# A change to a kernel

A Trainium2 kernel in raw Bass. Each change is traced through the code before it is run; then its result is given, and at the end why.

## The inputs

From the reference program:

~~~python
D_MODEL = 1024
BATCH = 1
SEQ = 512
DEPTH = 1
C_CONV = 512
CONV_WIDTH = 31
RW_HEADS = 8
RW_HEAD_DIM = 64
RW_WIDTH = RW_HEADS * RW_HEAD_DIM
LORA_W = 32
LORA_A = 32
LORA_G = 96
N_BRANCH = 2
PK_HEADS = 8
PK_DIM = 256
PK_HALF = PK_DIM // 2
N_KEYS = 128
N_EXPERTS = N_KEYS * N_KEYS
PK_TOPK = 16
EXPERT_BLOCK = 128
NORM_EPS = 1e-6
LN_EPS = 1e-5
GN_EPS = 64e-5
COL_CONV = 2 * C_CONV
COL_RKV = 3 * RW_WIDTH
COL_LORA = LORA_W + LORA_A + LORA_G
COL_GATE = N_BRANCH * D_MODEL
D_IN = COL_CONV + COL_RKV + COL_LORA + COL_GATE
kernel_name = 'hybrid_conv_rwkv7_peer_block'
_drawn_inputs = setup_inputs
def setup_inputs(seed: int = 0) -> dict:
    key = jax.random.key(seed)
    ks = jax.random.split(key, 40)
    f32 = jnp.float32
    L = DEPTH
    def nrm(k, shape, std):
        return jax.random.normal(k, shape, f32) * std
    def ones_noise(k, shape, base=1.0):
        return base + 0.05 * jax.random.normal(k, shape, f32)
    return {
        'x': jax.random.normal(ks[0], (BATCH, SEQ, D_MODEL), f32),
        'norm_mix_g': ones_noise(ks[1], (L, D_MODEL)),
        'w_in': nrm(ks[2], (L, D_MODEL, D_IN), D_MODEL ** -0.5),
        'conv_dw': nrm(ks[3], (L, CONV_WIDTH, C_CONV), CONV_WIDTH ** -0.5),
        'conv_dw_b': nrm(ks[4], (L, C_CONV), 0.02),
        'conv_ln_g': ones_noise(ks[5], (L, C_CONV)),
        'conv_ln_b': nrm(ks[6], (L, C_CONV), 0.02),
        'conv_pw': nrm(ks[7], (L, C_CONV, D_MODEL), C_CONV ** -0.5),
        'conv_pw_b': nrm(ks[8], (L, D_MODEL), 0.02),
        'rw_mu': jax.random.uniform(ks[9], (L, COL_RKV + COL_LORA), f32),
        'rw_w0': jax.random.uniform(ks[10], (L, RW_WIDTH), f32, -5.0, -1.0),
        'rw_w2': nrm(ks[11], (L, LORA_W, RW_WIDTH), 0.3 * LORA_W ** -0.5),
        'rw_a0': nrm(ks[12], (L, RW_WIDTH), 0.1),
        'rw_a2': nrm(ks[13], (L, LORA_A, RW_WIDTH), LORA_A ** -0.5),
        'rw_g2': nrm(ks[14], (L, LORA_G, RW_WIDTH), LORA_G ** -0.5),
        'rw_k_k': ones_noise(ks[15], (L, RW_WIDTH), 0.85),
        'rw_k_a': ones_noise(ks[16], (L, RW_WIDTH)),
        'rw_r_k': nrm(ks[17], (L, RW_HEADS, RW_HEAD_DIM), 0.1),
        'rw_gn_g': ones_noise(ks[18], (L, RW_WIDTH)),
        'rw_gn_b': nrm(ks[19], (L, RW_WIDTH), 0.02),
        'rw_w_o': nrm(ks[20], (L, RW_WIDTH, D_MODEL), RW_WIDTH ** -0.5),
        'w_out': nrm(ks[21], (L, D_MODEL, D_MODEL), D_MODEL ** -0.5),
        'norm_ffn_g': ones_noise(ks[22], (L, D_MODEL)),
        'peer_wq': nrm(ks[23], (L, D_MODEL, PK_HEADS * PK_DIM), D_MODEL ** -0.5),
        'peer_keys': nrm(ks[24], (L, PK_HEADS, 2, N_KEYS, PK_HALF), PK_HALF ** -0.5),
        'peer_u': nrm(ks[25], (L, N_EXPERTS, D_MODEL), D_MODEL ** -0.5),
        'peer_v': nrm(ks[26], (L, N_EXPERTS, D_MODEL), 0.25),
        'norm_f_g': ones_noise(ks[27], (D_MODEL,)),
    }
def setup_inputs(seed=0):
    import zlib
    import numpy as np
    out = dict(_drawn_inputs(seed))
    spreads = {}
    factors = {'conv_dw_b': 3.136,
     'conv_ln_b': 4.842,
     'conv_pw_b': 3.677,
     'rw_w2': 5.589,
     'rw_a0': 3.529,
     'rw_k_k': 12.095,
     'rw_gn_g': 3.119,
     'rw_gn_b': 15.329,
     'conv_ln_g': 3.101,
     'norm_ffn_g': 3.207}
    for name, (base, spread) in spreads.items():
        noise = np.random.default_rng([zlib.crc32(name.encode()), seed]).standard_normal(out[name].shape)
        drawn = base * np.exp(spread * noise) if base else spread * noise
        out[name] = __import__('jax').numpy.asarray(drawn.astype(out[name].dtype))
    for name, factor in factors.items():
        out[name] = (out[name] * factor).astype(out[name].dtype)
    return out
~~~

## The kernel

This version passes the check below. Parts that the changes do not touch are left out, as marked.

~~~python
from contextlib import ExitStack
import numpy as np
import concourse.bass as bass
from concourse import mybir
F32 = mybir.dt.float32
F32R = mybir.dt.float32r
U32 = mybir.dt.uint32
U16 = mybir.dt.uint16
ALU = mybir.AluOpType
ACT = mybir.ActivationFunctionType
AX = mybir.AxisListType
P = 128
D, T = 1024, 512
DC = D // P
CB = 512 // P
TAPS = 31
HEADS, HD = 8, 64
CHUNK = 64
TT = T // P
LW, LA, LG = 32, 32, 96
PKH, TOPK, NK = 8, 16, 128
NORM_EPS, LN_EPS, GN_EPS = 1e-6, 1e-5, 64e-5
C_ID, C_M1024, C_M512, C_HEAD1, C_CENTER, C_IOTA = range(6)
# ... lines 24 to 40 left out
G = 4
PRE = 2
NG = NK // G
DT = TT - 1
TD = DT * P
T_W = 32
NTB = TD // T_W
WI = TD // (2 * T_W)
NPRE = PRE * NG
PRE_W = 4 * WI
PRE_T = NPRE - PRE_W
# ... lines 52 to 58 stand in the diff
    def at(name, kb, shape, dt=F32):
        return nc.alloc_sbuf_tensor_at(name, shape, dt, offset=16512 + int(kb * KB))
    cst = at("cst", 0, [P, NCONST, P])
    sml = at("sml", 3, [P, NSMALL, HD])
    sel = at("sel", 5.5, [P, CB, HEADS])
    omka = at("omka", 5.625, [P, CB])
    omu = at("omu", 5.6875, [P, 14])
    rst = at("rst", 6, [P, T])
    vec = at("vec", 8, [P, NVEC])
    h = at("h", 12, [P, DC, T])
# ... lines 69 to 141 left out
    keys = at("keys", 48, [P, 2 * PKH, NK])
    tv = at("tv", 56, [P, TT, 2, PKH, TOPK])
    ti = at("ti", 60, [P, TT, 2, PKH, TOPK], U32)
    scr = at("scr", 64, [P, TT, NK])
# ... lines 146 to 150 left out
    cand = at("cand", 125, [P, PKH, TOPK, TOPK])
    cscr = at("cscr", 133, [P, 2, TOPK * TOPK])
    oneh = at("oneh", 157, [P, 2, TOPK, TOPK, PKH], U16)
    best = at("best", 181, [P, TT, PKH, TOPK])
    ci = at("ci", 167, [P, TT, PKH, TOPK], U32)
    c1 = at("c1", 169, [P, 2, P], U32)
    cw = at("cw", 170, [P, 2, TOPK, PKH], U16)
    iow = at("iow", 170.5, [P, TOPK, PKH], U16)
    tiw = at("tiw", 171, [P, 2, TOPK, PKH], U16)
# ... lines 160 to 169 stand in the diff
    vraw = at("vraw", 44, [P, G, D])
    vH = at("vH", 60, [P, G, D], F32R)
    vL = at("vL", 76, [P, G, D], F32R)
    ge = at("ge", 183, [P, 2, TD])
    aH = at("aH", 125, [P, G, TD], F32R)
# ... lines 175 to 181 stand in the diff
    identr = at("identr", 11, [P, P], F32R)
    ring = [at(f"ring{k}", o, [P, D]) for k, o in enumerate(RING)]
    spd = at("spd", 186.25, [P, SR])
    spg = at("spg", 186.3125, [P, SR])
    spa = at("spa", 186.375, [P, SR])
    ssq = at("ssq", 186.5, [P, TT])
    rtok = at("rtok", 11.5, [P, TT])
    rsf = at("rsf", 186.5625, [P, TT])
    gfb = at("gfb", 36, [P, D])
    yo = at("yo", 12, [P, TT, D])
    sqj = at("sqj", 28, [P, D])
    def C(i):
        return cst[:, i, :]
# ... lines 195 to 197 left out
    def bc1(a, n):
        return a.unsqueeze(2).broadcast_to([P, a.shape[1], n, a.shape[2]])
    def bc2(a, n):
        return a.unsqueeze(3).broadcast_to([P, a.shape[1], a.shape[2], n])
    def bc(col, n):
        return col.unsqueeze(2).broadcast_to([P, col.shape[1], n])
    def small(i):
        return sml[:, i, :].unsqueeze(1).unsqueeze(1).broadcast_to([P, 2, CB, HD])
# ... lines 206 to 234 left out
    with ExitStack() as ctx:
        def sem(name):
            return ctx.enter_context(nc.semaphore(name))
        units = [ctx.enter_context(nc.psum_tensor(f"unit{i}", [P, 2, 512], F32)) for i in range(4)]
        bank = [units[i // 2][:, i % 2, :] for i in range(8)]
        filled = [sem(f"bank{i}_filled") for i in range(8)]
        taken = [sem(f"bank{i}_taken") for i in range(8)]
        turn = {}
        fills, takes = [0] * 8, [0] * 8
        s_cst, s_lora, s_small, s_keys = (sem(n) for n in
                                          ["cst_loaded", "lora_loaded", "small_loaded", "keys_loaded"])
        s_x = [sem(f"x{i}_loaded") for i in range(4)]
        s_first, inverse4, rs_spread = sem("first_loaded"), sem("inverse4"), sem("rs_spread")
        sum_grown = sem("sum_grown")
        w_loaded = [sem(f"w{i}_loaded") for i in range(WRAW)]
        wh_ready, wl_ready = sem("wh_ready"), sem("wl_ready")
        wloh_ready, wlol_ready = sem("wloh_ready"), sem("wlol_ready")
        dve_order, pool_order = sem("dve_order"), sem("pool_order")
        h_new, h_high, h_split = sem("h_new"), sem("h_high"), sem("h_split")
        sq_ready = sem("sq_ready")
        xg_high, xg_split = sem("xg_high"), sem("xg_split")
        zero_ready, idle_ready = sem("zero_ready"), sem("idle_ready")
        lerp_part, lora_part, lora_ready = (sem(n) for n in [
            "lerp_part", "lora_part", "lora_ready"])
        kk_squared, kk_root, knorm_ready = sem("kk_squared"), sem("kk_root"), sem("knorm_ready")
        cum_ready, exps_ready, affine_ready, rr_ready = (sem(n) for n in [
            "cum_ready", "exps_ready", "affine_ready", "rr_ready"])
        rk_ready, feats_ready, bonus_ready = (sem(n) for n in [
            "rk_ready", "feats_ready", "bonus_ready"])
        masked = sem("masked")
        ysq_ready, gdev_ready, o_high, o_ready = (sem(n) for n in ["ysq_ready", "gdev_ready", "o_high", "o_ready"])
        conv_out, cy_sq, cdev_ready, cy_scaled, cy_act, cy_swish, cy_high, cy_ready = (sem(n) for n in [
            "conv_out", "cy_sq", "cdev_ready", "cy_scaled", "cy_act", "cy_swish", "cy_high", "cy_ready"])
        gate_stored = [sem(f"gate{i}_stored") for i in range(2)]
# ... lines 269 to 276 stand in the diff
        wst_stored = [sem(f"wst{i}_stored") for i in range(2)]
        u_loaded = [sem(f"u{i}_loaded") for i in range(G)]
        v_loaded = [sem(f"v{i}_loaded") for i in range(G)]
        wg_loaded = [sem(f"wg{i}_loaded") for i in range(2)]
        uh_ready, ul_ready, scores_done, gelu_ready = (sem(n) for n in [
            "uh_ready", "ul_ready", "scores_done", "gelu_ready"])
        act_ready, ah_ready, al_ready = sem("act_ready"), sem("ah_ready"), sem("al_ready")
        vh_ready, unit_done, acc_begun, tile_done = (sem(n) for n in [
            "vh_ready", "unit_done", "acc_begun", "tile_done"])
# ... lines 286 to 295 left out
        def wait_low(eng, q, g):
            mine = [x for x in range(G) if (x in POOL_V) == (g in POOL_V)]
            eng.wait_ge(vl_pool if g in POOL_V else vl_dve, len(mine) * q + mine.index(g) + 1)
        def wait_filled(eng, name):
            eng.wait_ge(filled[turn[name][0]], turn[name][1])
        def wait_taken(eng, name):
            eng.wait_ge(taken[turn[name][0]], turn[name][2])
# ... lines 303 to 306 left out
        def ps(name):
            return bank[turn[name][0]]
# ... lines 309 to 311 left out
        def _(pe):
            def begin(name, b):
# ... lines 314 to 318 left out
                return bank[b]
# ... lines 320 to 356 left out
            def mean_square(name, b, total, nth):
                o = begin(name, b)
                pe.wait_ge(sum_grown, (nth + 1) * DC)
                mm(o[:, :], C(C_M1024), total[:, :]).then_inc(filled[b], 1)
            def piece(n, k0, k1):
                o = begin(f"w{n}", 6 + n % 2) if k0 == 0 else bank[6 + n % 2]
# ... lines 363 to 372 left out
            def idle(count, n):
                for _ in range(count):
                    mm(bank[7][:, 0:n], zeros[:, 0:P], zeros[:, 0:n])
# ... lines 376 to 380 left out
            for t in range(TT):
                last = mm(o[:, t:t + 1], rs[:, tile(t)], C(C_M1024)[:, 0:1], t == 0, t == TT - 1)
# ... lines 383 to 385 left out
            for t in range(TT):
                last = mm(bank[3][:, tile(t)], root4[:, t:t + 1].broadcast_to([P, P]), C(C_ID))
# ... lines 388 to 414 left out
            def to_channels(o, col):
                for i in range(CB):
                    for q in range(2):
                        hd = q * CB + i
                        last = mm(o[half(q), i * P:(i + 1) * P], col[:, hd:hd + 1].broadcast_to([P, HD]), C(C_ID))
# ... lines 420 to 432 left out
            def products(t, which):
# ... lines 434 to 444 left out
                if which == 2:
                    for k in range(2):
                        last = mm(u[:, k, 256:512], C(C_HEAD1), pk[:, 2 * k:2 * k + 2, :])
                    last.then_inc(fill_sem(f"rk{t}"), 1)
            def token_major(t):
                pe.wait_ge(feats_ready, t + 1)
                for parts in ((("nktT", nkt), ("vT", v_in[:, :, tile(t)])), (("beT", be), ("keT", ke))):
                    u = begin_unit(*[f"{name}{t}" for name, _ in parts])
                    for k, (name, src) in enumerate(parts):
                        for i in range(CB):
                            last = pe.transpose(u[:, k, i * P:(i + 1) * P], src[:, i, :], C(C_ID))
# ... lines 456 to 585 left out
            def centre(t):
                u = begin_unit(f"gc{t}")
                wait_taken(pe, f"SR{t}")
                mm(u[:, 0, :], C(C_CENTER), yt[:, :, tile(t)]).then_inc(fill_sem(f"gc{t}"), 1)
# ... lines 590 to 602 left out
            def conv_mean():
                u = begin_unit("cmean")
                pe.wait_ge(conv_out, CB)
                for i in range(CB):
                    last = mm(u[:, 0, :], C(C_M512), cy[:, i, :], i == 0, i == CB - 1)
                last.then_inc(fill_sem("cmean"), 1)
            def conv_square(n, k0, k1):
                u = begin_unit("cvar")
                def one(t, i):
                    pe.wait_ge(cy_sq, i + 1)
                    last = mm(u[:, 0, t:t + 1], csq[:, i, tile(t)], C(C_M512)[:, 0:1],
# ... lines 614 to 617 left out
            def conv_back():
                u = begin_unit("cdev")
                pe.wait_ge(cdev_ready, 1)
                for t in range(TT):
                    last = mm(u[:, 0, tile(t)], cdev[:, t:t + 1].broadcast_to([P, P]), C(C_ID))
# ... lines 623 to 763 left out
            for t in range(TT):
                last = mm(o[:, t:t + 1], rs2[:, tile(t)], C(C_ID)[:, 0:1], t == 0, t == TT - 1)
# ... lines 766 to 768 left out
            for k in range(2):
                o = begin(f"ht{k}", 6 + k)
                for c in range(DC // 2):
                    src = slice(c * P, (c + 1) * P)
                    mm(o[:, src], h2H[:, 4 * k + c, TD:], identr[:, :], c == 0, False)
                    last = mm(o[:, src], h2L[:, 4 * k + c, TD:], identr[:, :], False, c == DC // 2 - 1)
                last.then_inc(fill_sem(f"ht{k}"), 1)
            for k in range(2):
                o = begin(f"xs{k}", 3 * k)
                for c in range(DC // 2):
                    last = pe.transpose(o[:, c * P:(c + 1) * P], x1[:, 4 * k + c, TD:], C(C_ID))
                last.then_inc(fill_sem(f"xs{k}"), 1)
            def scores(n, s, quarter=None):
                for k in range(3 * DC) if quarter is None else range(6 * quarter, 6 * quarter + 6):
# ... lines 783 to 785 left out
                    if k == 2 * DC:
                        pe.wait_ge(ul_ready, n + 1)
# ... lines 788 to 790 left out
                    last = mm(bank[4 + s][:, 0:TD], u[:, s, c, :], x[:, c, 0:TD], k == 0, k == 3 * DC - 1)
# ... lines 792 to 795 left out
            with pe.Fori(0, PRE_T // 4 - 1) as i:
                for j in range(4):
                    scores(4 * i + j, j % 2)
            def across(name, b, src):
                o = begin(name, b)
                for t in range(DT):
                    last = pe.transpose(o[:, tile(t)], src(t), C(C_ID))
                last.then_inc(fill_sem(name), 1)
            pe.sem_inc(wmm_done, 4)
            scores(PRE_T - 4, 0)
            scores(PRE_T - 3, 1)
            scores(PRE_T - 2, 0)
            pe.wait_ge(ee_ready, 1)
            across("gtT", 2, lambda t: best[:, t].rearrange("p a b -> p (a b)"))
            pe.wait_ge(ee_picked, TT)
            across("e2T", 1, lambda t: ee[:, t, 1, :])
            across("e1T", 0, lambda t: ee[:, t, 0, :])
            scores(PRE_T - 1, 1)
            for b in range(8):
                pe.wait_ge(taken[b], takes[b])
            with pe.Fori(0, WI) as i:
# ... lines 817 to 823 stand in the diff
                        for k in range(4):
                            last = mm(o[:, k * P:(k + 1) * P], oh2[:, b, k, :], rh[:, b, k, :])
                        last.then_inc(wmm_done, 1)
                        scores(PRE_T + 4 * i + j, j % 2, b)
            pe.wait_ge(wst_ready, 2 + 16 * WI)
            for t in range(DT):
                for c in range(DC):
                    last = pe.matmul(acc[t][:, c // 4, (c % 4) * P:(c % 4 + 1) * P], x1[:, c, tile(t)], C(C_ID),
                                     start=c % 4 == 0, stop=False, is_transpose=True, skip_group_check=True)
            last.then_inc(acc_begun, 1)
            pe.sem_inc(unit_done, G)
            def unit(q, g, final=False):
                pe.wait_ge(al_ready, G * q + g + 3)
# ... lines 837 to 845 left out
            def group(q, more):
                for g in range(G):
                    unit(q, g, not more and g == G - 1)
                    if more and g % 2:
                        scores(NPRE + 2 * (q + 1) + g // 2, g // 2)
            scores(NPRE, 0)
            scores(NPRE + 1, 1)
            with pe.Fori(0, NG // 2 - 1) as i:
                group(2 * i, True)
                group(2 * i + 1, True)
            group(NG - 2, True)
            group(NG - 1, False)
        @block.sync
        def _(sp):
# ... lines 860 to 874 left out
            with sp.Fori(1, NW // WRAW) as i:
                for s in range(WRAW):
                    sp.wait_ge(wl_ready, WRAW * i + s - WRAW + 1)
                    sp.dma_start(wraw[:, s, :, :], wall[bass.ds(WRAW * i + s, 1)].rearrange(
                        "o p c n -> p (o c) n")).then_inc(w_loaded[s], 16)
            def load_u(row, slot):
                src = uT[row] if isinstance(row, int) else uT[bass.ds(row, 1)].rearrange("o p c n -> p (o c) n")
                sp.dma_start(uraw[:, slot, :, :], src).then_inc(u_loaded[slot], 16)
            def pre_row(i, j):
                return 2 * G * i + G * (j // 2) + j % 2
# ... lines 885 to 892 stand in the diff
                sp.wait_ge(gelu_ready, n + 3)
                dst = g_dram[n] if isinstance(n, int) else g_dram[bass.ds(n, 1)].rearrange("n p t -> p (n t)")
                sp.dma_start(dst, ge[:, s, :]).then_inc(g_stored[s], 16)
            wait_filled(sp, f"wo{DC - 1}")
            for j in range(4):
                load_u(pre_row(0, j), j)
            with sp.Fori(0, PRE_T // 4) as i:
                for j in range(4):
                    sp.wait_ge(ul_ready, 4 * i + j + 1)
# ... lines 902 to 904 left out
            for g in range(G):
                load_v(0, g)
            def beside_w(i, last):
                for j in range(4):
                    n = PRE_T + 4 * i + j
                    sp.wait_ge(ul_ready, n + 1)
                    load_u(G * (j // 2) + PRE + j % 2 if last else pre_row(PRE_T // 4 + i + 1, j), j)
                    if last and j == 3:
                        first_wg()
                    if j % 2:
# ... lines 915 to 929 stand in the diff
                beside_w(i, False)
            beside_w(WI - 1, True)
            for i in range(2):
                sp.wait_ge(wst_stored[i], 16 * NTB // 2)
                sp.wait_ge(g_stored[i], 16 * NPRE // 2)
            load_wg(1, 1)
            def group_loads(q, par, more):
                if more:
                    for s in range(2):
                        sp.wait_ge(ul_ready, NPRE + 2 * q + s + 1)
                        load_u(G * (q + 2) + PRE + s, 2 * par + s)
                for g in range(G):
                    if g == G - 1 and more:
                        sp.wait_ge(act_ready, G * q + 2 * G)
                        load_wg(q + 2, par)
                    wait_low(sp, q, g)
                    load_v(q + 1, g)
            with sp.Fori(0, NG // 2 - 1) as i:
                group_loads(2 * i, 0, True)
                group_loads(2 * i + 1, 1, True)
            group_loads(NG - 2, 0, False)
            sp.wait_ge(scores_done, NK)
# ... lines 952 to 958 left out
        def _(act):
            def fn(out, in_, f, **kw):
                return act.activation(out, in_, f, **kw)
# ... lines 962 to 969 left out
            def split_h(n):
# ... lines 971 to 975 left out
                fn(wH[:, n % WSPL, :, :], wraw[:, n % WRAW, :, :], ACT.Copy).then_inc(wh_ready, 1)
# ... lines 977 to 983 left out
            fn(wloH[:, :, :], wlo[:, :, :], ACT.Copy).then_inc(wloh_ready, 1)
# ... lines 985 to 989 left out
            for c in range(DC):
                act.wait_ge(h_new, c + 1)
                fn(hH[:, c, :], h[:, c, :], ACT.Copy).then_inc(h_high, 1)
            for name, dst, n, col in (("lora_a", lwa, LW + LA, 12), ("lora_b", lgs, LG, 13)):
                wait_filled(act, name)
                fn(dst[0:n, :], ps(name)[0:n, :], ACT.Copy, scale=omu[0:n, col:col + 1]).then_inc(lora_part, 1)
# ... lines 996 to 999 left out
            def decay_and_a(t):
# ... lines 1001 to 1008 left out
                for i in range(CB):
                    fn(kn[:, i, :], k_in[:, i, tile(t)], ACT.Copy, scale=vc("kk", i))
# ... lines 1011 to 1014 left out
            def r_scaled(t):
                if t:
                    wait_filled(act, f"rk{t - 1}")
                for i in range(CB):
                    last = fn(pk[:, i, :], r_in[:, i, tile(t)], ACT.Copy, scale=vc("rk", i))
# ... lines 1020 to 1025 left out
            for n in range(W_CONV):
                wait_filled(act, f"w{n}")
                dst = {"k": k_in, "r": r_in, "v": v_in}[KRV[n // CB]]
                fn(dst[:, n % CB, :], ps(f"w{n}")[:, :], ACT.Copy, scale=omu[:, n:n + 1]).then_inc(lerp_part, 1)
# ... lines 1030 to 1056 left out
            def token_copies(t):
                s = t % 2
                for k, (name, dst) in enumerate((("nktT", nm[s][:, :, 0:HD]), ("vT", v_tok[s][:, :, :]),
                                                 ("beT", bm[s][:, :, 0:HD]), ("keT", ke_tok[s][:, :, :]))):
                    wait_filled(act, f"{name}{t}")
                    fn(heads(dst), pu(f"{name}{t}")[:, k % 2, :].rearrange("p (c q n) -> p q c n", q=2, n=HD),
                       ACT.Copy).then_inc(take_sem(f"{name}{t}"), 1)
            def value_copies(a, b):
                for k, t in enumerate((a, b)):
                    wait_filled(act, f"MV{t}")
                    fn(nm[t % 2][:, :, HD:], pu(f"MV{t}")[:, k, :].rearrange("p (c n) -> p c n", n=HD),
                       ACT.Copy).then_inc(take_sem(f"MV{t}"), 1)
            def inverse_copies(lv, a, b):
                for i, t in enumerate((a, b)):
                    for k, (name, dst) in enumerate((("N", nn), ("NT", nt))):
# ... lines 1072 to 1075 left out
                        fn(dst[t % 2][:, :, :].rearrange("p (q c) n -> p q (c n)", q=2),
                           pu(f"{name}{lv}_{t}")[:, :, cols:cols + 256], ACT.Copy).then_inc(
                               take_sem(f"{name}{lv}_{t}"), 1)
            def solved_copy(t):
                wait_filled(act, f"WS{t}")
                fn(ws[t % 2][:, :, :].rearrange("p a b -> p (a b)"), pu(f"WS{t}")[:, :, :].rearrange("p a b -> p (a b)"),
                   ACT.Copy).then_inc(take_sem(f"WS{t}"), 1)
            def input_copies(t):
                wait_filled(act, f"Y{t}")
                fn(bst[t % 2][:, :, :, :].rearrange("p a b c -> p a (b c)"), pu(f"B{t}")[:, :, 0:256],
                   ACT.Copy).then_inc(take_sem(f"B{t}"), 1)
                wait_taken(act, f"rk{t}")
                fn(by_chunk(yt, t), pu(f"Y{t}")[:, :, 256:].rearrange("p q (c n) -> p q c n", n=CHUNK),
                   ACT.Copy).then_inc(take_sem(f"Y{t}"), 1)
# ... lines 1090 to 1094 left out
            def centred(t):
# ... lines 1096 to 1098 left out
                src = pu(f"gc{t}")[:, 0, :].rearrange("p (c n) -> p c n", n=P)
                fn(gsq[:, :, :], src, ACT.Square).then_inc(ysq_ready, 1)
                fn(yt[:, :, tile(t)], src, ACT.Copy).then_inc(take_sem(f"gc{t}"), 1)
# ... lines 1102 to 1105 left out
            def o_split(t):
                wait_taken(act, f"gg{t}")
                fn(oH[:, :, tile(t)], yt[:, :, tile(t)], ACT.Copy).then_inc(o_high, 1)
# ... lines 1109 to 1190 left out
            for i in range(CB):
                act.wait_ge(cy_swish, i + 1)
                fn(cyH[:, i, :], cy[:, i, :], ACT.Copy).then_inc(cy_high, 1)
# ... lines 1194 to 1196 left out
            for d in range(DC):
# ... lines 1198 to 1200 left out
                fn(mixH[:, d, :], mm_[:, d % 2, :], ACT.Copy).then_inc(mix_high, 1)
            for d in range(DC):
# ... lines 1203 to 1205 left out
                fn(xgH[:, d, :], x1[:, d, :], ACT.Copy, scale=vc("gffn", d)).then_inc(xg_high, 1)
# ... lines 1207 to 1209 left out
            fn(identr[:, :], C(C_ID), ACT.Copy).then_inc(ident_ready, 1)
            for m in range(2 * PKH):
# ... lines 1212 to 1214 left out
                fn(qt[:, m % 2, :], ps(f"q{m}")[:, :], ACT.Copy).then_inc(take_sem(f"q{m}"), 1)
# ... lines 1216 to 1219 left out
                elif 2 <= m < DC + 2:
                    act.wait_ge(h_new, DC + m - 1)
                    fn(h2H[:, m - 2, :], h2f[:, m - 2, :], ACT.Copy).then_inc(h_high, 1)
                if m == 2 * PKH - 2:
                    act.wait_ge(wl_ready, NW)
                    act.wait_ge(u_loaded[0], 16)
                    fn(uH[:, 0, :, :], uraw[:, 0, :, :], ACT.Copy).then_inc(uh_ready, 1)
            wait_filled(act, "rt")
            fn(rtok[:, :], ps("rt")[:, 0:TT], ACT.Copy).then_inc(take_sem("rt"), 1)
            for name, dst in (("ht", h2T), ("xs", accs)):
                for k in range(2):
                    wait_filled(act, f"{name}{k}")
                    fn(dst[:, k * 512:(k + 1) * 512], ps(f"{name}{k}")[:, :], ACT.Copy).then_inc(
                        take_sem(f"{name}{k}"), 1)
            def u_high(n, lap, slot):
                act.wait_ge(u_loaded[slot], 16 * lap + 16)
                if not (isinstance(n, int) and n < 2):
                    act.wait_ge(scores_done, n - 1)
                fn(uH[:, slot % 2, :, :], uraw[:, slot, :, :], ACT.Copy).then_inc(uh_ready, 1)
            def gelu(n, s):
                act.wait_ge(scores_done, n + 1)
                fn(ge[:, s, :], bank[4 + s][:, 0:TD], ACT.Gelu).then_inc(gelu_ready, 1)
            def ahead(n0, i, j):
                u_high(n0 + 4 * i + j + 1, n0 // 4 + i + (j + 1) // 4, (j + 1) % 4)
            act.sem_inc(gelu_ready, 2)
# ... lines 1245 to 1254 left out
            with act.Fori(1, PRE_T // 4 - 1) as i:
# ... lines 1256 to 1258 left out
            def across_copy(j, name):
                wait_filled(act, name)
                fn(et[:, j, :], ps(name)[:, 0:TD], ACT.Copy).then_inc(take_sem(name), 1)
            last = PRE_T // 4 - 1
            before_gelu(last, 0)
            act.wait_ge(best_sub, 1)
            for t in range(TT):
                last_exp = fn(best[:, t], best[:, t], ACT.Exp, scale=rtok[:, t:t + 1])
            last_exp.then_inc(best_exp, 1)
            gelu(4 * last, 0)
            before_gelu(last, 1)
            gelu(4 * last + 1, 1)
            before_gelu(last, 2)
            gelu(4 * last + 2, 0)
            before_gelu(last, 3)
            across_copy(2, "gtT")
            across_copy(1, "e2T")
            gelu(4 * last + 3, 1)
            act.sem_inc(wst_ready, 2)
            def w_batches(i, j):
# ... lines 1279 to 1286 stand in the diff
                        act.wait_ge(wst_stored[j // 2], 16 * i)
                    w_batches(i, j)
                    ahead(PRE_T, i, j + 1)
                    act.wait_ge(g_stored[j % 2], 16 * (PRE_T // 2 + 2 * i + j // 2))
                    gelu(PRE_T + 4 * i + j, j % 2)
            ahead(PRE_T, 0, 0)
            beside_w(0, True)
            with act.Fori(1, WI) as i:
                beside_w(i, False)
            def a_high(q, g):
                act.wait_ge(act_ready, G * q + g + 1 + G)
                act.wait_ge(unit_done, G * q + g + 1)
                fn(aH[:, g, :], af[:, g % 2, :], ACT.Copy).then_inc(ah_ready, 1)
            def v_high(q, g):
                act.wait_ge(v_loaded[g], 16 * q + 16)
                act.wait_ge(unit_done, G * q + g + 1)
                fn(vH[:, g, :], vraw[:, g, :], ACT.Copy).then_inc(vh_ready, 1)
            def own_gelu(q, s):
                act.wait_ge(act_ready, G * q + s + 3)
                gelu(NPRE + 2 * q + s, s)
# ... lines 1307 to 1309 left out
            for s in range(2):
                act.wait_ge(g_stored[s], 16 * NPRE // 2)
            def step(i, par, more):
                q = 2 * i + par
                lap, base = NPRE // 4 + i + par, 2 * (1 - par)
# ... lines 1315 to 1318 left out
                if more:
                    u_high(NPRE + 2 * (q + 1), lap, base)
                if par:
# ... lines 1322 to 1325 left out
                if more:
                    u_high(NPRE + 2 * (q + 1) + 1, lap, base + 1)
                a_high(q, 3)
                v_high(q, 3)
            with act.Fori(0, NG // 2 - 1) as i:
                step(i, 0, True)
                step(i, 1, True)
            step(NG // 2 - 1, 0, True)
            step(NG // 2 - 1, 1, False)
            def square_sum(n, t, src):
                if n:
                    act.wait_ge(squared, n)
                fn(sqj[:, :], src, ACT.Square, accum_out=ssq[:, t:t + 1]).then_inc(squared, 1)
# ... lines 1339 to 1346 left out
        def _(dve):
            count = [0]
            def tick(ins):
                count[0] += 1
                ins.then_inc(dve_order, 1)
                return count[0]
            def after(mark=None):
                dve.wait_ge(dve_order, mark or count[0])
            tt, tsc, stt = dve.tensor_tensor, dve.tensor_scalar, dve.scalar_tensor_tensor
# ... lines 1356 to 1379 left out
            tick(tsc(omka[:, :], vc("ka", 0, CB), -1.0, 1.0, ALU.mult, ALU.add))
            tick(tsc(omu[:, :], vc("mu", 0, 14), -1.0, 1.0, ALU.mult, ALU.add))
# ... lines 1382 to 1384 left out
            for c in range(DC + 1):
                if c < DC:
                    stt(h[:, c, :], xin[:, c, :], vc("gmix", c), bank[3][:, :], ALU.mult, ALU.mult).then_inc(h_new, 1)
# ... lines 1388 to 1412 left out
            def features_b(t, beside=None):
# ... lines 1414 to 1430 left out
                ends = pend[:, t].unsqueeze(3).broadcast_to([P, CB, 2, CHUNK])
# ... lines 1432 to 1440 left out
            for n in range(W_CONV):
# ... lines 1442 to 1444 left out
                if n == 4:
                    wait_filled(dve, "knorm")
                    tsc(flat(knorm[:, :, :]), pu("knorm")[:, 0, 0:TT * HEADS], 1e-24, None, ALU.max).then_inc(
# ... lines 1448 to 1460 left out
            def taps(k):
                for i, j in tap_order[done_taps[0]:done_taps[0] + k]:
                    done_taps[0] += 1
                    if j == 0:
                        wait_taken(dve, f"w{W_CONV + 2 * i + 1}")
                        ins = tsc(cy[:, i, :], glu[:, i, 0:T], vc("dw", i * TAPS), vc("dwb", i), ALU.mult, ALU.add)
                    else:
                        after(last_tap[i])
                        ins = stt(cy[:, i, :], glu[:, i, j:j + T], vc("dw", i * TAPS + j), cy[:, i, :],
                                  ALU.mult, ALU.add)
                    if j < TAPS - 1:
                        last_tap[i] = tick(ins)
                    else:
                        ins.then_inc(conv_out, 1)
# ... lines 1475 to 1516 left out
            def ends_diagonal(t):
                wait_filled(dve, f"NT4_{t}")
                return tick(tt(trans[t % 2][:, :, :, :], small(S_ID),
                               pend[:, t].rearrange("p c q -> p q c").unsqueeze(3).broadcast_to([P, 2, CB, HD]),
                               ALU.mult))
            def transfers(t, mark):
                src = pu(f"at{t}")[:, :, :].rearrange("p q (c n) -> p q c n", n=P)
                wait_filled(dve, f"rt{t}")
                after(mark)
                tt(trans[t % 2][:, :, :, :], src[:, :, :, 0:HD], trans[t % 2][:, :, :, :], ALU.add).then_inc(
                    take_sem(f"at{t}"), 1)
                tt(by_chunk(r_in, t), src[:, :, :, HD:], by_chunk(r_in, t), ALU.add).then_inc(take_sem(f"rt{t}"), 1)
# ... lines 1529 to 1536 left out
            def state_added(t):
                wait_filled(dve, f"SR{t}")
                wait_taken(dve, f"Y{t}")
                if t:
                    dst, src = yt[:, :, tile(t)], pu(f"SR{t}")[:, 0, :].rearrange("p (c n) -> p c n", n=P)
                else:
                    dst = yt[:, :, CHUNK:P]
                    src = pu(f"SR{t}")[:, 0, :].rearrange("p (c n) -> p c n", n=P)[:, :, CHUNK:]
                tt(dst, src, dst, ALU.add).then_inc(take_sem(f"SR{t}"), 1)
# ... lines 1546 to 1548 left out
            def group_out(t):
                wait_taken(dve, f"gc{t}")
                wait_filled(dve, f"gr{t}")
                for i in range(CB):
                    ins = stt(yt[:, i, tile(t)], yt[:, i, tile(t)], vc("gng", i), pu(f"gr{t}")[:, 0, i * P:(i + 1) * P],
                              ALU.mult, ALU.mult)
                ins.then_inc(take_sem(f"gr{t}"), 1)
# ... lines 1556 to 1723 left out
            for m in range(2 * PKH):
# ... lines 1725 to 1728 left out
                S = [ps(f"sc{m}")[:, t * P:(t + 1) * P] for t in range(TT)]
# ... lines 1730 to 1734 left out
                for t in range(TT):
                    tick(dve.max_index(ti[:, t, half, hd, 0:8], v8[t], S[t]))
                    ins = dve.match_replace(scr[:, t, :], v8[t], S[t], -3.0e38)
                    if t < TT - 1:
                        tick(ins)
                ins.then_inc(take_sem(f"sc{m}"), 1)
# ... lines 1741 to 1749 left out
            def gates_below_best():
                tick(dve.tensor_copy(gsum[:, :, :], best[:, :, :, 0]))
                after()
                tt(rows, rows, bc(flat_sum, TOPK), ALU.subtract).then_inc(best_sub, 1)
            def gates_divided():
                dve.wait_ge(best_exp, 1)
# ... lines 1756 to 1762 left out
            tick(dve.tensor_copy(iow[:, :, :], bc(C(C_IOTA)[:, 0:TOPK], PKH)))
            for t in range(TT):
# ... lines 1765 to 1780 left out
                tick(tsc(c1[:, 0, :], cflat, 4, None, ALU.logical_shift_right))
                tick(tsc(c1[:, 1, :], cflat, TOPK - 1, None, ALU.bitwise_and))
# ... lines 1783 to 1788 left out
                for j in range(2):
                    tick(tt(oneh[:, j], cw[:, j, :, :].unsqueeze(1).broadcast_to([P, TOPK, TOPK, PKH]),
                            bc1(iow[:, :, :], TOPK), ALU.is_equal))
# ... lines 1792 to 1804 left out
                    if j == 0:
                        tick(picked)
                picked.then_inc(ee_picked, 1)
                after()
                dve.wait_ge(ee_picked, t + 1)
            stt(idx[:, :], ee[:, DT, 0, :], float(NK), ee[:, DT, 1, :], ALU.mult, ALU.add).then_inc(idx_ready, 1)
            def u_low(n, slot):
                dve.wait_ge(uh_ready, n + 1)
                tt(uL[:, slot % 2, :, :], uraw[:, slot, :, :], uH[:, slot % 2, :, :], ALU.subtract).then_inc(
# ... lines 1814 to 1821 stand in the diff
                for j in range(4):
                    for b in range(4):
# ... lines 1824 to 1836 stand in the diff
                    dve.wait_ge(wg_loaded[par], 32 * i + (32 if par else 64))
                if g >= PRE:
# ... lines 1839 to 1846 stand in the diff
            def v_low(q, g):
                if g in POOL_V:
                    return
                dve.wait_ge(vh_ready, G * q + g + 1)
                tt(vL[:, g, :], vraw[:, g, :], vH[:, g, :], ALU.subtract).then_inc(vl_dve, 1)
            def dot(i, k):
                dve.wait_ge(row_loaded[k], 32 * i + 16)
                stt(ring[k][:, :], ring[k][:, :], 1.0, h2T[:, :], ALU.mult, ALU.mult,
                    accum_out=spd[:, k:k + 1]).then_inc(row_used, 1)
            def gate(i):
                dve.wait_ge(sp_gelu, i + 1)
                tt(spa[:, :], spg[:, :], best[:, DT].rearrange("p a b -> p (a b)")[:, bass.ds(SR * i, SR)],
                   ALU.mult).then_inc(sp_gated, 1)
            def add_row(i, k):
                dve.wait_ge(row_loaded[k], 32 * i + 32)
                if k == 0:
                    dve.wait_ge(sp_gated, i + 1)
                dve.wait_ge(row_used, 2 * SR * i + SR + k)
                stt(accs[:, :], ring[k][:, :], spa[:, k:k + 1], accs[:, :], ALU.mult, ALU.add).then_inc(row_used, 1)
            dve.wait_ge(ee_ready, 1)
            wait_taken(dve, "ht1")
# ... lines 1868 to 1873 stand in the diff
                base = 2 * (1 - par)
                def row(k):
                    if par == 0:
                        dot(i, k)
                    else:
                        add_row(i, k)
                weigh(i, par, 0)
                v_low(q, 0)
                a_low(q, 0)
                if not par:
                    row(0)
                weigh(i, par, 1)
                if not par:
# ... lines 1887 to 1889 left out
                if par:
# ... lines 1891 to 1894 left out
                weigh(i, par, 2)
                row(3)
                a_low(q, 2)
                if more:
                    u_low(NPRE + 2 * (q + 1), base)
# ... lines 1900 to 1902 left out
                weigh(i, par, 3)
                row(6)
                a_low(q, 3)
                if more:
                    u_low(NPRE + 2 * (q + 1) + 1, base + 1)
                v_low(q, 3)
                row(7)
            with dve.Fori(0, NG // 2 - 1) as i:
                step(i, 0, True)
                step(i, 1, True)
            step(NG // 2 - 1, 0, True)
            step(NG // 2 - 1, 1, False)
            dve.wait_ge(gf_loaded, 16)
            for n, t in enumerate((DT, *range(DT))):
# ... lines 1917 to 1919 left out
                src = accs[:, :] if t == DT else acc[t][:, :, :].rearrange("p a b -> p (a b)")
                for cols in parts(t):
                    stt(yo[:, t, cols], src[:, cols], rsf[:, t:t + 1], gfb[:, cols], ALU.mult, ALU.mult).then_inc(
                        y_ready, 1)
        @block.gpsimd
        def _(pool):
# ... lines 1926 to 1964 left out
            def u_low(n, slot):
                pool.wait_ge(uh_ready, n + 1)
                pool.tensor_tensor(uL[:, slot % 2, :, :], uraw[:, slot, :, :], uH[:, slot % 2, :, :],
                                   ALU.subtract).then_inc(ul_ready, 1)
            def fetch(n):
                i, half, k = n // (2 * SR), n // SR % 2, n % SR
                if n >= SR:
                    pool.wait_ge(row_used, n - SR + 1)
                pool.indirect_dma_start(
                    out=ring[k][:, :], out_offset=None, in_=(u_tab, v_tab)[half],
                    in_offset=bass.IndirectOffsetOnAxis(ap=idx[:, SR * i + k:SR * i + k + 1], axis=0)
                ).then_inc(row_loaded[k], 16)
# ... lines 1977 to 2002 stand in the diff
            pool.wait_ge(acc_begun, 1)
            for n in range(2, 6):
                fetch(n)
            for i in range(2):
                pool.wait_ge(wst_stored[i], 16 * NTB // 2)
            for n in range(6, SR):
                fetch(n)
            for q in range(NG):
                for part in range(2):
                    if 2 * part + 1 in POOL_V:
                        v_low(q, 2 * part + 1)
                    if q + 1 < NG:
                        for k in range(SR // 2):
                            fetch(SR * (q + 1) + SR // 2 * part + k)
def constants():
# ... lines 2018 to 2023 left out
    c[C_IOTA] = j + 0 * i
# ... lines 2025 to 2037 left out
    reset = np.broadcast_to((np.arange(T) % CHUNK != 0).astype(np.float32), (P, T))
# ... lines 2039 to 2041 left out
def kernel(x, norm_mix_g, w_in, conv_dw, conv_dw_b, conv_ln_g, conv_ln_b, conv_pw, conv_pw_b,
# ... lines 2043 to 2075 left out
    arrays = {
# ... lines 2077 to 2084 left out
        "w2a2": np.concatenate([np.asarray(rw_w2)[0], np.asarray(rw_a2)[0]], 0),
        "g2": np.asarray(rw_g2)[0],
        "keysT": np.asarray(peer_keys)[0].reshape(2 * PKH, NK, P).transpose(2, 0, 1),
        "uT": np.asarray(peer_u)[0].reshape(NK, NK, DC, P).transpose(0, 3, 2, 1),
        "u_tab": np.asarray(peer_u)[0],
        "v_tab": np.asarray(peer_v)[0],
        "gfrow": np.broadcast_to(np.asarray(norm_f_g), (P, D)),
    }
    nc = bacc.Bacc("TRN2", target_bir_lowering=False, num_devices=1)
    args = {}
# ... lines 2095 to 2101 stand in the diff
    build(nc, **args)
    r = run_bass_kernel_spmd(nc, [arrays], core_ids=[0])
    return r.results[0]["y"].reshape(1, T, D)
~~~

## The check

Each version is built for the chip and then run in the instruction-level simulator with its race detector on. The run must end, and the outputs must be finite and agree with the reference within bounds. A version can fail by a data race, a semaphore race, a deadlock, NaN or inf, wrong values, a read of memory that it has not written, or a refusal by the build. The simulator fills memory that was never written with NaN and refuses most reads of bytes that still belong to an earlier tile.

## Change 1, to the kernel above

~~~diff
--- before.py
+++ after.py
@@ -52,7 +52,6 @@
 SR = 8
 RING = (169, 173, 191, 195, 199, 203, 149, 153)
 POOL_V = ()
-POOL_HOT = 2
 KB = 1024
 def build(nc, xT, consts, smalls, sels, reset, vecs, wlora, wall, w2a2, g2, keysT, uT, u_tab, v_tab, gfrow,
           w_dram, g_dram, gate_dram, y):
@@ -160,10 +159,9 @@
     ee = at("ee", 172, [P, TT, 2, P])
     gsum = at("gsum", 186, [P, TT, PKH])
     et = at("et", 76, [P, 3, TD])
-    e2s = at("e2s", 186.75, [P, 2 * T_W])
     oh2 = at("oh2", 60, [P, 4, 4, P])
     rh = at("rh", 68, [P, 4, 4, P])
-    wst = at("wst", 125, [P, 2, NK, T_W])
+    wst = at("wst", 125, [P, 2, NG, T_W, G])
     uraw = at("uraw", 12, [P, G, DC, P])
     uH = at("uH", 28, [P, 2, DC, P], F32R)
     uL = at("uL", 36, [P, 2, DC, P], F32R)
@@ -175,7 +173,7 @@
     aL = at("aL", 131, [P, G, TD], F32R)
     gl = at("gl", 137, [P, 2, PRE, TD])
     af = at("af", 3, [P, 2, TD])
-    wg = at("wg", 157, [P, 2, NTB, G, T_W])
+    wg = at("wg", 157, [P, 2, TD, G])
     h2T = at("h2T", 187, [P, D])
     accs = at("accs", 177, [P, D])
     idx = at("idx", 9, [P, P], U32)
@@ -269,8 +267,7 @@
         gate_loaded = [sem(f"gate{i}_loaded") for i in range(2)]
         mixed, mix_high = sem("mixed"), sem("mix_high")
         mix_ready, xr_loaded = sem("mix_ready"), sem("xr_loaded")
-        best_sub, best_exp, oh2_ready, batch_begun = (sem(n) for n in [
-            "best_sub", "best_exp", "oh2_ready", "batch_begun"])
+        best_sub, best_exp = sem("best_sub"), sem("best_exp")
         g_stored = [sem(f"g{i}_stored") for i in range(2)]
         ee_picked, ee_ready = sem("ee_picked"), sem("ee_ready")
         rh_ready, wmm_done, wst_ready = sem("rh_ready"), sem("wmm_done"), sem("wst_ready")
@@ -817,7 +814,6 @@
                 for j in range(4):
                     for b in range(4):
                         batch = 16 * i + 4 * j + b
-                        pe.wait_ge(oh2_ready, batch + 1)
                         pe.wait_ge(rh_ready, batch + 1)
                         pe.wait_ge(wst_ready, batch + 1)
                         o = bank[6 + b % 2]
@@ -885,8 +881,8 @@
             def load_v(q, g):
                 sp.dma_start(vraw[:, g, :], v_tab[bass.ds((G * q + g) * P, P), :]).then_inc(v_loaded[g], 16)
             def load_wg(q, par):
-                sp.dma_start(wg[:, par], w_dram[:, :, bass.ds(q * G, G), :].rearrange("b p e t -> p b e t")
-                             ).then_inc(wg_loaded[par], 16)
+                src = w_dram[q] if isinstance(q, int) else w_dram[bass.ds(q, 1)].rearrange("q p t e -> p (q t) e")
+                sp.dma_start(wg[:, par], src).then_inc(wg_loaded[par], 16)
                 sp.dma_start(gl[:, par], g_dram[bass.ds(q * PRE, PRE)].rearrange("n p t -> p n t")
                              ).then_inc(wg_loaded[par], 16)
             def store_g(n, s):
@@ -915,15 +911,15 @@
                         sp.wait_ge(wst_ready, 2 + 16 * i + 8 * (j // 2) + 8)
                         b = j // 2
                         if last:
-                            sp.dma_start(wg[:, 0, NTB - 2 + b], wst[:, b, 0:G, :]).then_inc(wg_loaded[0], 16)
-                        sp.dma_start(w_dram[bass.ds(2 * i + b, 1)].rearrange("b p e t -> p (b e) t"),
-                                     wst[:, b, :, :]).then_inc(wst_stored[b], 16)
+                            sp.dma_start(wg[:, 0, T_W * (NTB - 2 + b):T_W * (NTB - 1 + b), :], wst[:, b, 0]
+                                         ).then_inc(wg_loaded[0], 16)
+                        sp.dma_start(w_dram[:, :, bass.ds(2 * T_W * i + T_W * b, T_W), :].rearrange(
+                            "q p t e -> p q t e"), wst[:, b]).then_inc(wst_stored[b], 16)
                     store_g(n, j % 2)
             def first_wg():
                 for i in range(2):
                     sp.wait_ge(wst_stored[i], 16 * (NTB // 2 - 1))
-                sp.dma_start(wg[:, 0, 0:NTB - 2], w_dram[0:NTB - 2, :, 0:G, :].rearrange("b p e t -> p b e t")
-                             ).then_inc(wg_loaded[0], 16)
+                sp.dma_start(wg[:, 0, 0:T_W * (NTB - 2), :], w_dram[0, :, 0:T_W * (NTB - 2), :]).then_inc(wg_loaded[0], 16)
                 sp.wait_ge(wst_stored[0], 16 * NTB // 2)
                 sp.dma_start(gl[:, 0], g_dram[0:PRE].rearrange("n p t -> p n t")).then_inc(wg_loaded[0], 16)
             with sp.Fori(0, WI - 1) as i:
@@ -1279,8 +1275,8 @@
                 for b in range(4):
                     act.wait_ge(wmm_done, 4 + 16 * i + 4 * j + b + 1)
                     o = 4 * (4 * (j % 2) + b)
-                    fn(wst[:, j // 2, :, o:o + 4].rearrange("p e t -> p t e"),
-                       bank[6 + b % 2][:, :].rearrange("p (t e) -> p t e", t=4), ACT.Copy).then_inc(wst_ready, 1)
+                    fn(wst[:, j // 2, :, o:o + 4, :].rearrange("p q t e -> p t q e"),
+                       bank[6 + b % 2][:, :].rearrange("p (t q e) -> p t q e", t=4, e=G), ACT.Copy).then_inc(wst_ready, 1)
             def beside_w(i, first):
                 for j in range(4):
                     if not first and j % 2 == 0:
@@ -1814,8 +1810,6 @@
                     ul_ready, 1)
             wait_filled(dve, "e1T")
             dve.tensor_copy(et[:, 0, :], ps("e1T")[:, 0:TD]).then_inc(take_sem("e1T"), 1)
-            dve.wait_ge(ul_ready, PRE_T)
-            u_low(PRE_T, 0)
             for name in ("e1T", "e2T", "gtT"):
                 wait_taken(dve, name)
             with dve.Fori(0, WI) as i:
@@ -1824,13 +1818,10 @@
                         dve.wait_ge(wmm_done, 16 * i + 4 * j + b + 1)
                         for k in range(4):
                             tok = bass.ds(2 * T_W * i + 16 * j + 4 * b + k, 1)
-                            ins = tsc(rh[:, b, k, :], C(C_IOTA), et[:, 0, tok], et[:, 2, tok],
-                                      ALU.is_equal, ALU.mult)
-                            if k >= POOL_HOT:
-                                ins = tsc(oh2[:, b, k, :], C(C_IOTA), et[:, 1, tok], None, ALU.is_equal)
-                        ins.then_inc(rh_ready, 1)
-                        if b == 2:
-                            u_low(PRE_T + 4 * i + j + 1, (j + 1) % 4)
+                            tsc(rh[:, b, k, :], C(C_IOTA), et[:, 0, tok], et[:, 2, tok], ALU.is_equal, ALU.mult)
+                        four = et[:, 1, bass.ds(2 * T_W * i + 16 * j + 4 * b, 4)]
+                        tt(oh2[:, b, :, :], C(C_IOTA).unsqueeze(1).broadcast_to([P, 4, P]),
+                           four.unsqueeze(2).broadcast_to([P, 4, P]), ALU.is_equal).then_inc(rh_ready, 1)
             def weigh(i, par, g):
                 q = 2 * i + par
                 if g == 0:
@@ -1839,8 +1830,7 @@
                     dve.wait_ge(gelu_ready, NPRE + 2 * q + g - PRE + 3)
                 dve.wait_ge(al_ready, G * q + g + 1)
                 src = gl[:, par, g, :] if g < PRE else ge[:, g - PRE, :]
-                tt(af[:, g % 2, :].rearrange("p (b t) -> p b t", t=T_W), src.rearrange("p (b t) -> p b t", t=T_W),
-                   wg[:, par, :, g, :], ALU.mult).then_inc(act_ready, 1)
+                tt(af[:, g % 2, :], src, wg[:, par, :, g], ALU.mult).then_inc(act_ready, 1)
             def a_low(q, g):
                 dve.wait_ge(ah_ready, G * q + g + 1)
                 tt(aL[:, g, :], af[:, g % 2, :], aH[:, g, :], ALU.subtract).then_inc(al_ready, 1)
@@ -1868,6 +1858,7 @@
             wait_taken(dve, "xs1")
             dve.sem_inc(act_ready, G)
             dve.sem_inc(al_ready, 2)
+            dve.wait_ge(ul_ready, NPRE + 1)
             u_low(NPRE + 1, 1)
             def step(i, par, more):
                 q = 2 * i + par
@@ -1977,26 +1968,13 @@
             with pool.Fori(0, PRE_T // 4) as i:
                 for j in range(4):
                     u_low(4 * i + j, j)
-            wait_taken(pool, "e2T")
+            u_low(PRE_T, 0)
             pool.wait_ge(idx_ready, 1)
-            def hots(i):
-                pool.tensor_copy(e2s[:, :], et[:, 1, bass.ds(2 * T_W * i, 2 * T_W)]).then_inc(pool_order, 1)
-                pool.wait_ge(pool_order, i + 1)
+            fetch(0)
+            fetch(1)
+            with pool.Fori(0, WI) as i:
                 for j in range(4):
-                    for b in range(4):
-                        pool.wait_ge(wmm_done, 16 * i + 4 * j + b + 1)
-                        pool.sem_inc(batch_begun, 1)
-                        for k in range(POOL_HOT):
-                            tok = 16 * j + 4 * b + k
-                            ins = pool.tensor_scalar(oh2[:, b, k, :], C(C_IOTA), e2s[:, tok:tok + 1], None,
-                                                     ALU.is_equal)
-                        ins.then_inc(oh2_ready, 1)
-                pool.wait_ge(oh2_ready, 16 * i + 16)
-            for n in range(2):
-                hots(n)
-                fetch(n)
-            with pool.Fori(2, WI) as i:
-                hots(i)
+                    u_low(PRE_T + 4 * i + j + 1, (j + 1) % 4)
             def v_low(q, g):
                 pool.wait_ge(vh_ready, G * q + g + 1)
                 pool.tensor_tensor(vL[:, g, :], vraw[:, g, :], vH[:, g, :], ALU.subtract).then_inc(vl_pool, 1)
@@ -2095,7 +2073,7 @@
     for name, a in arrays.items():
         arrays[name] = a = np.ascontiguousarray(a)
         args[name] = nc.dram_tensor(name, a.shape, mybir.dt.from_np(a.dtype), kind="ExternalInput").ap()
-    args["w_dram"] = nc.dram_tensor("w_dram", (NTB, P, NK, T_W), F32, kind="Internal").ap()
+    args["w_dram"] = nc.dram_tensor("w_dram", (NG, P, TD, G), F32, kind="Internal").ap()
     args["g_dram"] = nc.dram_tensor("g_dram", (NPRE, P, TD), F32, kind="Internal").ap()
     args["gate_dram"] = nc.dram_tensor("gate_dram", (2 * DC, P, T), F32, kind="Internal").ap()
     args["y"] = nc.dram_tensor("y", (TT, P, D), F32, kind="ExternalOutput").ap()
~~~

### Trace

1. The hunks in order.
- `POOL_HOT` and `e2s` are removed. `wst` becomes `[P, 2, NG, T_W, G]` and `wg` becomes `[P, 2, TD, G]`.
- Semaphores `oh2_ready` and `batch_begun` go, along with PE's wait on `oh2_ready`.
- `load_wg`, the `wst` stores and `first_wg` take the new layout. ACT's bank 6/7 copy writes `p t q e`.
- DVE loses `u_low(PRE_T..NPRE)` and builds all of `oh2` with one `tensor_tensor` per batch. `weigh` reads `wg[:, par, :, g]`. DVE gains a wait on `ul_ready` at `NPRE + 1`.
- Pool loses `wait_taken(pool, "e2T")` and `hots`, and gains `u_low` for 40 to 64. `fetch(0)` and `fetch(1)` now directly follow `idx_ready`.
- `w_dram` becomes `(NG, P, TD, G)`.

2. Constants and space: TD = 384, NTB = 12, WI = 6, NG = 32, NPRE = 64, PRE_T = 40. `wst` is 2·32·32·4·4 B = 32 KiB, at 125 to 157. `wg` is 2·384·4·4 B = 12 KiB, at 157 to 169. Both sizes are unchanged, so no buffer grows.

3. Does the new layout keep each weight in its place? A bank row holds 4 tokens of 128 first keys, split `(t q e)` with e = 4, so the key is 4q + e. For batch (i, j, b) the token is 64i + 16j + 4b + k. ACT writes half `j // 2` at `o = 16(j % 2) + 4b`, so the slot spans 0 to 31. SP stores at `2 * T_W * i + T_W * b`. For i = 5, j = 3, b = 3, k = 3 that is 320 + 32 + 31 = 383, the last token. `weigh` for (q, g) reads key 4q + g across all 384 tokens. The values line up.

4. DMA shapes. Each store is `[P, 32, 32, 4]` on both sides, with 512-byte runs in DRAM and partitions outermost. `wst[:, b, 0]` is `[P, 32, 4]`, and the `wg` slice 32·(10+b) to 32·(11+b) has the same shape. `first_wg` fills tokens 0 to 319 after both store semaphores reach 16·5, which covers ten blocks. `"q p t e -> p (q t) e"` joins a dimension of size 1, as `load_u` does. Nothing is out of bounds.

5. Are the new DVE operands legal? `C(C_IOTA).unsqueeze(1).broadcast_to([P, 4, P])` and `four` both start at partition 0 in SBUF, so their quadrants are equal. `weigh` reads `wg` with a step of 4 elements, which is slower but legal. ACT's output has three free dimensions.

6. Is `rh` or `oh2` slot b overwritten too early? PE adds 4 to `wmm_done` first. DVE waits for n + 1 before batch n, so batches up to n - 4 are done, and batch n - 4 was that slot's last user. PE waits `rh_ready >= batch + 1`, and the increment sits on the final `tt`, behind the four `tsc` on the strictly FIFO Vector queue. DVE also waits for all three of `e1T`, `e2T` and `gtT` to be taken before it reads `et`. This holds.

7. Counting `ul_ready`. Pool's first loop gives 40 and `u_low(PRE_T, 0)` makes 41. The new loop runs n = 41 (i = 0, j = 0) to n = 64 (i = 5, j = 3), giving 65. DVE then waits for `NPRE + 1` = 65 before its own `u_low(65, 1)`, so the two engines' increments are ordered. Slots: (j + 1) % 4 equals n % 4, since 40 is a multiple of 4.

8. Is `uL` safe when Pool overwrites it? ACT's `u_high(n)` waits `scores_done >= n - 1`, so scores n - 2 are done before `uh_ready` reaches n + 1. Pool's write to `uL[n % 2]` follows that. SP reloads `uraw` only after `ul_ready >= n + 1`. ACT's `ahead` goes as far as 65, so no wait starves.

9. The removed Pool waits. Formerly `wait_taken(pool, "e2T")` stood before the fetches, and `hots(0)` waited for `wmm_done` up to 16, meaning real batches were done; those need `rh_ready`, and so `e1T` taken. `fetch(0)` and `fetch(1)` came after that. The new order is `u_low(PRE_T, 0)`, `pool.wait_ge(idx_ready, 1)`, `fetch(0)`, `fetch(1)`.

10. What do the fetches write? `RING` begins `(169, 173, ...)`, and each ring tile is 4 KiB. `ring[0]` is 169 to 173 and `ring[1]` is 173 to 177. `ee = at("ee", 172, [P, TT, 2, P])` is 4 KiB, 172 to 176, with 1 KiB per t. So `ring[0]` covers all of `ee[:, 0]`, and `ring[1]` covers `ee[:, 1]` to `ee[:, 3]`.

11. Who still reads `ee`? PE does, in `across("e2T", 1, lambda t: ee[:, t, 1, :])` and `across("e1T", 0, lambda t: ee[:, t, 0, :])`, t = 0 to 2, after `pe.wait_ge(ee_picked, TT)`. DVE issues the `idx` `stt` with `idx_ready` once `ee_picked` is 4. PE and Pool are thus released by sibling events: `idx_ready` says DVE has finished with `ee`, but says nothing of PE.

12. Can `u_low(PRE_T, 0)` supply the missing order? It waits `uh_ready >= 41`, which is ACT's `u_high(40)`. In ACT's program that precedes `across_copy(2, "gtT")` and `across_copy(1, "e2T")`, since `ahead(PRE_T, 0, 0)` after them is already 41. It asks for `scores_done >= 39`, i.e. `scores(PRE_T - 2, 0)`, which PE issues before any transpose. Hence neither `e2T` nor `e1T` is implied.

13. Do the fetches themselves wait? `fetch` waits on `row_used` only when `n >= SR`, so n = 0 and 1 wait for nothing. The Trainium skill's page DMA: Bandwidth & Descriptors says the waiting is done on the issuing sequencer before dispatch, and that the SDMA engines wait on no semaphore. Pool's queue therefore gives the only guard, and it has none against PE. The DMA write into 172 to 176 and PE's reads of `ee` are unordered. A concrete schedule: PE is still in `gtT` when the rows land on `ee`.

14. Could DMA latency of about a microsecond hide it? It might keep the values right on a given run, but it orders nothing. The overlaps of `ring[0]` with `c1`, `cw`, `iow` and `tiw` are DVE's, and DVE's queue finishes them before the `idx` instruction.

15. Weighing. The relayout, the counts and the operands hold. The one fault is the lost ordering between PE's transposes of `ee` and the first two gathers into `ring[0]` and `ring[1]`. Wrong values are only possible, on a late PE, whereas the missing order exists on every schedule. The forecast is a data race in SBUF.

Verdict before the run: it fails with a data race (chance of passing: 7 in 100).

### Result

The version failed with a data race.

~~~text
RaceCondition: Single-core race (core 0)
WRITE(ring0_187) without proper synchronization with prior op READ(ee_165) which is PE instruction #4749, but this WRITE is only synchronized with PE instructions through #4742. The current op is SDMA packets on SWDGE queue 0 (qPoolDynamic) engines 0,1,2,3,4,5,6,7,8,9,10,11,12,13,14,15 (#34 on engine 0).
Prior Instruction I-4818 :  PE Matmult wait:S[bank0_taken]>=61 out=[dt.float32@unit0_set:[[1024, 128], [1, 128]]] in=[dt.float32@cst_49_set:[[768, 128], [1, 128]], dt.float32@ee_165_set:[[1024, 128], [1, 128]]] start_tensor_calc=True stop_tensor_calc=True is_transpose=True tile_size=(128, 128) tile_position=(0, 0) 
Current Instruction I-10823 :  PL DMACopy out=[dt.float32@ring0_187_set:[[1024, 128], [1, 1024]]] in=[dt.float32@u_tab_set:[[1024, 16384], [1, 1024]], dt.uint32@idx_185_set:[[128, 128], [1, 1]], R[Pool_last_index_10821]] queue=qPoolDynamic mode=Copy oob_is_err=True cce_op=AluOpType.bypass single_packet=False ant_dge_precooked=False  update:S[row0_loaded]+=16
~~~

## Trying a fix

Step 11 found it: `ring0`'s gather needs PE through #4749, a read of `ee` into bank 0 that is `e1T`, but is ordered only through #4742. Pool must wait until `e1T`, the last transposes, is taken. Placed before `fetch(0)`, the wait covers `ring1` too.

~~~diff
--- before.py
+++ after.py
@@ -1970,4 +1970,5 @@
                     u_low(4 * i + j, j)
             u_low(PRE_T, 0)
+            wait_taken(pool, "e1T")
             pool.wait_ge(idx_ready, 1)
             fetch(0)
~~~

DVE takes `e1T` only after PE has filled it, and PE issues `e2T` first, so both gathers follow every read of `ee`. Deadlock is unlikely: the transposes need scores only through `PRE_T - 2`, and Pool has already supplied 41 `ul_ready` increments. No count or space total changes. The remaining risk is a second fault hidden by the first, in the relayout or the moved `u_low` calls. Chance of passing: 88 in 100.

The patched version passed the check.

The run confirms that the wait on `e1T` in front of `fetch(0)` closes the race and starves no engine in the simulator; the patched version was not run on a chip. The patch cures the fault. It waits for DVE's copy as well as for the transposes, slightly more than `wait_filled(pool, "e1T")` would ask, and holds back both gathers and Pool's later `u_low` calls. Every part of the change stays.

## Why change 1 failed

The deciding rule comes from the code and the message: `fetch` must be ordered after the last PE read of the bytes it overwrites. Before the change `hots(0)` gave that order: its waits on `wmm_done` up to 16 cover 12 real batches, and these follow the DVE wait for `e1T` to be taken. A chip would be exposed too: engines are unsynchronized, and a row landing early would corrupt the transposed keys (not run).

The trace in hindsight. Steps 9 to 13 decided it: the lost Pool waits, the overlap of `ring[0]` and `ring[1]` with `ee`, and the absence of any wait in `fetch` for n below 8. Step 12 places `u_high(40)` ahead of the two `across_copy` calls, but the call itself is not printed (probably it is inside `before_gelu`, whose body is left out). Step 13 says that Pool's queue has no guard against PE. That holds for the transposes of `ee`, but not for all of PE's work: the message shows the gather ordered with PE through #4742, and the wait of step 12 orders Pool behind earlier scores. Step 14, on `c1`, `cw`, `iow` and `tiw`, rests partly on left-out DVE lines. The patched version keeps the new layout, the `oh2` build and the `ul_ready` counts and passes the check, which bears the trace out on these and on the overlaps of step 14 for the simulator. It does not test step 12, because the added wait orders Pool behind the transposes wherever `u_high(40)` stands.

To carry over. When work moves off an engine that also issues DMAs, list the waits that go with it and check each buffer the next DMA overwrites against every engine that reads or writes the old tile. A semaphore from one reader, here DVE's `idx_ready`, does not by itself cover another reader such as PE.
